# Even-layer input projection: last quarter of each weight tile multiplied in plain fp32 straight from the landing buffer, with the streaming semaphores recounted

A Trainium2 kernel in raw Bass, reviewed for correctness before it was run.

## The reference

~~~python
import math
import jax
import jax.numpy as jnp
from jax import lax
import numpy as np
D_MODEL = 2048
BATCH = 1
SEQ = 256
DEPTH = 2
DEC_BATCH = 8
DEC_SEQ = 1
PAST_LEN = 2048
PAGE_SIZE = 128
N_EVEN = (DEPTH + 1) // 2
N_ODD = DEPTH // 2
HEAD_DIM = 128
H_A = D_MODEL // (2 * HEAD_DIM)
DK_A = HEAD_DIM
DV_A = HEAD_DIM
H_B = D_MODEL // (2 * HEAD_DIM)
DH_B = HEAD_DIM
MOBA_BLOCK = 256
MOBA_TOPK = 3
MOBA_QCHUNK = 16
ROT_DIM = DH_B // 4
ROPE_THETA = 500000.0
H_C = 8
DK_C = D_MODEL // H_C
DV_C = D_MODEL // H_C
RET_THETA = 10000.0
SCAN_CHUNK = 64
D_FF = 256 * ((8 * D_MODEL // 3 + 255) // 256)
CONV_W = 3
EPS = 1e-6
A_W = H_A * DK_A
B_W = H_B * DH_B
EVEN_IN = 4 * A_W + 3 * B_W
ODD_IN = 2 * H_C * DK_C + 2 * H_C * DV_C
PAGES_PER_BLOCK = MOBA_BLOCK // PAGE_SIZE
kernel_name = 'hgrn2_moba_retention_convffn_step'
def rms_norm(x, g):
    x32 = x.astype(jnp.float32)
    y = x32 * lax.rsqrt(jnp.mean(x32 * x32, axis=-1, keepdims=True) + EPS)
    return (y * g.astype(jnp.float32)).astype(x.dtype)
def head_rms_norm(o, g):
    return o * lax.rsqrt(jnp.mean(o * o, axis=-1, keepdims=True) + EPS) * g.astype(jnp.float32)
def head_layer_norm(o, g):
    oc = o - jnp.mean(o, axis=-1, keepdims=True)
    return oc * lax.rsqrt(jnp.mean(oc * oc, axis=-1, keepdims=True) + EPS) * g.astype(jnp.float32)
def rope(x, pos, rot_dim, theta):
    half = rot_dim // 2
    inv = theta ** (-jnp.arange(half, dtype=jnp.float32) / half)
    ang = pos.astype(jnp.float32)[:, None] * inv[None, :]
    cos = jnp.cos(ang)[:, None, :]
    sin = jnp.sin(ang)[:, None, :]
    x32 = x.astype(jnp.float32)
    x1 = x32[..., :half]
    x2 = x32[..., half:rot_dim]
    out = jnp.concatenate([x1 * cos - x2 * sin, x2 * cos + x1 * sin, x32[..., rot_dim:]], axis=-1)
    return out.astype(x.dtype)
def gla_scan(q, k, v, logf, s0):
    B, H, T, _ = q.shape
    C = math.gcd(T, SCAN_CHUNK)
    n = T // C
    mask = jnp.tril(jnp.ones((C, C), dtype=bool))
    def split(a):
        return jnp.moveaxis(a.reshape(B, H, n, C, a.shape[-1]), 2, 0)
    def step(S, xs):
        qc, kc, vc, lc = xs
        b = jnp.cumsum(lc, axis=2)
        o_inter = jnp.einsum('bhcd,bhde->bhce', qc * jnp.exp(b), S)
        diff = b[:, :, :, None, :] - b[:, :, None, :, :]
        dec = jnp.exp(jnp.where(mask[:, :, None], diff, -jnp.inf))
        att = jnp.einsum('bhtd,bhsd,bhtsd->bhts', qc, kc, dec)
        o = o_inter + jnp.einsum('bhts,bhse->bhte', att, vc)
        bl = b[:, :, -1:, :]
        S = jnp.exp(bl[:, :, 0, :])[..., None] * S + jnp.einsum('bhsd,bhse->bhde', kc * jnp.exp(bl - b), vc)
        return S, o
    S, o = lax.scan(step, s0, (split(q), split(k), split(v), split(logf)))
    return jnp.moveaxis(o, 0, 2).reshape(B, H, T, -1), S
def retention_scan(q, k, v, s0):
    B, H, T, _ = q.shape
    C = math.gcd(T, SCAN_CHUNK)
    n = T // C
    lg = jnp.log(1.0 - 2.0 ** (-5.0 - jnp.arange(H, dtype=jnp.float32)))
    i = jnp.arange(C, dtype=jnp.float32)
    mask = jnp.tril(jnp.ones((C, C), dtype=bool))
    dmat = jnp.exp(jnp.where(mask, (i[:, None] - i[None, :]) * lg[:, None, None], -jnp.inf))
    inter = jnp.exp((i[None, :] + 1.0) * lg[:, None])
    state_dec = jnp.exp((C - 1.0 - i[None, :]) * lg[:, None])
    chunk_dec = jnp.exp(C * lg)
    def split(a):
        return jnp.moveaxis(a.reshape(B, H, n, C, a.shape[-1]), 2, 0)
    def step(S, xs):
        qc, kc, vc = xs
        att = jnp.einsum('bhtd,bhsd->bhts', qc, kc) * dmat
        o = jnp.einsum('bhts,bhse->bhte', att, vc) + jnp.einsum('bhtd,bhde->bhte', qc, S) * inter[:, :, None]
        S = chunk_dec[:, None, None] * S + jnp.einsum('bhsd,bhse->bhde', kc * state_dec[:, :, None], vc)
        return S, o
    S, o = lax.scan(step, s0, (split(q), split(k), split(v)))
    return jnp.moveaxis(o, 0, 2).reshape(B, H, T, -1), S
def moba_prompt(q, k, v):
    B, T, H, D = q.shape
    scale = D ** -0.5
    nb = -(-T // MOBA_BLOCK)
    tpad = nb * MOBA_BLOCK
    qh = jnp.moveaxis(q, 1, 2)
    pad = ((0, 0), (0, 0), (0, tpad - T), (0, 0))
    kb = jnp.pad(jnp.moveaxis(k, 1, 2), pad).reshape(B, H, nb, MOBA_BLOCK, D)
    vb = jnp.pad(jnp.moveaxis(v, 1, 2), pad).reshape(B, H, nb, MOBA_BLOCK, D)
    kmean = jnp.mean(kb.astype(jnp.float32), axis=3)
    qblk = jnp.arange(T) // MOBA_BLOCK
    kk = max(1, min(MOBA_TOPK, nb - 1))
    gate = jnp.einsum('bhtd,bhjd->bhtj', qh.astype(jnp.float32), kmean)
    gate = jnp.where(jnp.arange(nb)[None, :] < qblk[:, None], gate, -jnp.inf)
    _, idx = lax.top_k(gate, kk)
    valid = idx < qblk[:, None]
    qn = MOBA_QCHUNK
    n = T // qn
    bi = jnp.arange(B)[:, None, None, None]
    hi = jnp.arange(H)[None, :, None, None]
    def chunk(a):
        return jnp.moveaxis(a.reshape(B, H, n, qn, a.shape[-1]), 2, 0)
    def body(xs):
        qc, ic, okc, start = xs
        blk = start // MOBA_BLOCK
        k_own = lax.dynamic_index_in_dim(kb, blk, axis=2, keepdims=False)
        v_own = lax.dynamic_index_in_dim(vb, blk, axis=2, keepdims=False)
        tq = start + jnp.arange(qn)
        tk = blk * MOBA_BLOCK + jnp.arange(MOBA_BLOCK)
        s_own = jnp.einsum('bhqd,bhsd->bhqs', qc, k_own).astype(jnp.float32) * scale
        s_own = jnp.where(tk[None, :] <= tq[:, None], s_own, -jnp.inf)
        k_sel = kb[bi, hi, ic]
        v_sel = vb[bi, hi, ic]
        s_sel = jnp.einsum('bhqd,bhqksd->bhqks', qc, k_sel).astype(jnp.float32) * scale
        s_sel = jnp.where(okc[..., None], s_sel, -jnp.inf).reshape(B, H, qn, kk * MOBA_BLOCK)
        p = jax.nn.softmax(jnp.concatenate([s_sel, s_own], axis=-1), axis=-1).astype(v.dtype)
        p_sel = p[..., :kk * MOBA_BLOCK].reshape(B, H, qn, kk, MOBA_BLOCK)
        return (jnp.einsum('bhqks,bhqksd->bhqd', p_sel, v_sel)
                + jnp.einsum('bhqs,bhsd->bhqd', p[..., kk * MOBA_BLOCK:], v_own))
    starts = jnp.arange(n) * qn
    o = lax.map(body, (chunk(qh), chunk(idx), chunk(valid), starts))
    o = jnp.moveaxis(o, 0, 2).reshape(B, H, T, D)
    return jnp.moveaxis(o, 1, 2)
def gather_blocks(pool, li, page_table, blk_idx):
    B, T, H, kk = blk_idx.shape
    logical = blk_idx[..., None] * PAGES_PER_BLOCK + jnp.arange(PAGES_PER_BLOCK)
    phys = page_table[jnp.arange(B)[:, None, None, None, None], logical]
    rows = pool[li, phys[..., None], jnp.arange(PAGE_SIZE), jnp.arange(H)[:, None, None, None]]
    return rows.reshape(B, T, H, kk, MOBA_BLOCK, pool.shape[-1])
def moba_sample(q, k, v, cache_k, cache_v, li, page_table):
    DB, T, H, D = q.shape
    scale = D ** -0.5
    n_full = PAST_LEN // MOBA_BLOCK
    tail = PAST_LEN - n_full * MOBA_BLOCK
    k_past = cache_k[li, page_table].reshape(DB, PAST_LEN, H, D)
    if tail > 0:
        v_tail = cache_v[li, page_table[:, n_full * PAGES_PER_BLOCK:]].reshape(DB, tail, H, D)
        own_k = jnp.concatenate([k_past[:, n_full * MOBA_BLOCK:].astype(k.dtype), k], axis=1)
        own_v = jnp.concatenate([v_tail.astype(v.dtype), v], axis=1)
    else:
        own_k, own_v = k, v
    jk = jnp.arange(tail + T)
    own_mask = jk[None, :] <= tail + jnp.arange(T)[:, None]
    s_own = jnp.einsum('bthd,bshd->bths', q, own_k).astype(jnp.float32) * scale
    s_own = jnp.where(own_mask[:, None, :], s_own, -jnp.inf)
    if n_full > 0:
        kk = min(MOBA_TOPK, n_full)
        kmean = jnp.mean(k_past[:, :n_full * MOBA_BLOCK].astype(jnp.float32).reshape(DB, n_full, MOBA_BLOCK, H, D), axis=2)
        gate = jnp.einsum('bthd,bjhd->bthj', q.astype(jnp.float32), kmean)
        _, idx = lax.top_k(gate, kk)
        k_sel = gather_blocks(cache_k, li, page_table, idx).astype(q.dtype)
        v_sel = gather_blocks(cache_v, li, page_table, idx).astype(v.dtype)
        s_sel = jnp.einsum('bthd,bthksd->bthks', q, k_sel).astype(jnp.float32).reshape(DB, T, H, kk * MOBA_BLOCK) * scale
        p = jax.nn.softmax(jnp.concatenate([s_sel, s_own], axis=-1), axis=-1).astype(v.dtype)
        p_sel = p[..., :kk * MOBA_BLOCK].reshape(DB, T, H, kk, MOBA_BLOCK)
        return (jnp.einsum('bthks,bthksd->bthd', p_sel, v_sel)
                + jnp.einsum('bths,bshd->bthd', p[..., kk * MOBA_BLOCK:], own_v))
    p = jax.nn.softmax(s_own, axis=-1).astype(v.dtype)
    return jnp.einsum('bths,bshd->bthd', p, own_v)
def even_mix(h, pos, w_in, w_out, gn, lb, s0, attn):
    B, T, _ = h.shape
    z = h @ w_in
    qa, fa, ia, ga, qb, kb, vb = jnp.split(z, [A_W, 2 * A_W, 3 * A_W, 4 * A_W, 4 * A_W + B_W, 4 * A_W + 2 * B_W], axis=-1)
    def heads(a, nh):
        return jnp.moveaxis(a.reshape(B, T, nh, -1), 1, 2).astype(jnp.float32)
    lbh = lb.reshape(H_A, 1, DK_A)
    logf = jnp.logaddexp(jnp.log(lbh), jnp.log1p(-lbh) + jax.nn.log_sigmoid(heads(fa, H_A)))
    ka = -jnp.expm1(logf)
    va = jax.nn.silu(heads(ia, H_A))
    oa, S = gla_scan(heads(qa, H_A), ka, va, logf, s0.astype(jnp.float32))
    oa = head_rms_norm(oa, gn.reshape(H_A, 1, DV_A))
    oa = jnp.moveaxis(oa, 1, 2).reshape(B, T, A_W) * jax.nn.sigmoid(ga.astype(jnp.float32))
    qb = rope(qb.reshape(B, T, H_B, DH_B), pos, ROT_DIM, ROPE_THETA)
    kb = rope(kb.reshape(B, T, H_B, DH_B), pos, ROT_DIM, ROPE_THETA)
    vb = vb.reshape(B, T, H_B, DH_B)
    ob = attn(qb, kb, vb).reshape(B, T, B_W)
    y = jnp.concatenate([oa.astype(h.dtype), ob.astype(h.dtype)], axis=-1) @ w_out
    return y, S, kb, vb
def odd_mix(h, pos, w_in, w_out, gn, s0):
    B, T, _ = h.shape
    z = h @ w_in
    q, k, v, g = jnp.split(z, [H_C * DK_C, 2 * H_C * DK_C, 2 * H_C * DK_C + H_C * DV_C], axis=-1)
    q = rope(q.reshape(B, T, H_C, DK_C), pos, DK_C, RET_THETA)
    k = rope(k.reshape(B, T, H_C, DK_C), pos, DK_C, RET_THETA)
    v = v.reshape(B, T, H_C, DV_C)
    def heads(a):
        return jnp.moveaxis(a, 1, 2).astype(jnp.float32)
    o, S = retention_scan(heads(q), heads(k) * (DK_C ** -0.5), heads(v), s0.astype(jnp.float32))
    o = head_layer_norm(o, gn.reshape(H_C, 1, DV_C))
    o = jnp.moveaxis(o, 1, 2).reshape(B, T, H_C * DV_C) * jax.nn.silu(g.astype(jnp.float32))
    return o.astype(h.dtype) @ w_out, S
def conv_ffn(h, w_in, cw, cb, w_out, buf):
    T = h.shape[1]
    up = h @ w_in
    a, b = up[..., :D_FF], up[..., D_FF:]
    ap = jnp.concatenate([buf.astype(a.dtype), a], axis=1)
    conv = cb.astype(a.dtype)
    for j in range(CONV_W):
        conv = conv + cw[j] * ap[:, j:j + T]
    y = (jax.nn.silu(conv) * b) @ w_out
    return y, ap[:, T:]
def run_trunk(x, pos, attn, s_hgrn, s_ret, s_conv, weights):
    (lb_all, norm_mix, norm_ffn, norm_final, w_in_even, w_out_even, gn_hgrn,
     w_in_odd, w_out_odd, gn_ret, w_ffn_in, conv_w, conv_b, w_ffn_out) = weights
    new_k, new_v, new_h, new_r, new_c = [], [], [], [], []
    for l in range(DEPTH):
        h = rms_norm(x, norm_mix[l])
        if l % 2 == 0:
            e = l // 2
            def attn_e(q, k, v, e=e):
                return attn(e, q, k, v)
            y, S, k_rows, v_rows = even_mix(h, pos, w_in_even[e], w_out_even[e], gn_hgrn[e], lb_all[e], s_hgrn[e], attn_e)
            new_h.append(S)
            new_k.append(k_rows)
            new_v.append(v_rows)
        else:
            r = l // 2
            y, S = odd_mix(h, pos, w_in_odd[r], w_out_odd[r], gn_ret[r], s_ret[r])
            new_r.append(S)
        x = x + y.astype(x.dtype)
        h = rms_norm(x, norm_ffn[l])
        y, buf = conv_ffn(h, w_ffn_in[l], conv_w[l], conv_b[l], w_ffn_out[l], s_conv[l])
        x = x + y.astype(x.dtype)
        new_c.append(buf)
    return (rms_norm(x, norm_final), jnp.stack(new_k), jnp.stack(new_v),
            jnp.stack(new_h), jnp.stack(new_r), jnp.stack(new_c))
def setup_inputs(seed: int = 0) -> dict:
    key = jax.random.key(seed)
    ks = jax.random.split(key, 24)
    f32 = jnp.float32
    n_pages = PAST_LEN // PAGE_SIZE
    used = DEC_BATCH * n_pages
    n_pool = used + max(1, used // 4)
    def nrm(k, shape, s):
        return jax.random.normal(k, shape, f32) * s
    perm = jax.random.permutation(ks[0], n_pool)
    page_table = perm[:used].reshape(DEC_BATCH, n_pages).astype(jnp.int32)
    return {
        'x_prompt': nrm(ks[1], (BATCH, SEQ, D_MODEL), 1.0),
        'x_sample': nrm(ks[2], (DEC_BATCH, DEC_SEQ, D_MODEL), 1.0),
        'cache_k': nrm(ks[3], (N_EVEN, n_pool, PAGE_SIZE, H_B, DH_B), 1.0),
        'cache_v': nrm(ks[4], (N_EVEN, n_pool, PAGE_SIZE, H_B, DH_B), 1.0),
        'page_table': page_table,
        'state_hgrn': nrm(ks[5], (N_EVEN, DEC_BATCH, H_A, DK_A, DV_A), 0.5),
        'state_ret': nrm(ks[6], (N_ODD, DEC_BATCH, H_C, DK_C, DV_C), 1.0),
        'state_conv': nrm(ks[7], (DEPTH, DEC_BATCH, CONV_W - 1, D_FF), 1.0),
        'norm_mix': 1.0 + nrm(ks[8], (DEPTH, D_MODEL), 0.05),
        'norm_ffn': 1.0 + nrm(ks[9], (DEPTH, D_MODEL), 0.05),
        'norm_final': 1.0 + nrm(ks[10], (D_MODEL,), 0.05),
        'w_in_even': nrm(ks[11], (N_EVEN, D_MODEL, EVEN_IN), D_MODEL ** -0.5),
        'w_out_even': nrm(ks[12], (N_EVEN, A_W + B_W, D_MODEL), (A_W + B_W) ** -0.5),
        'gn_hgrn': 1.0 + nrm(ks[13], (N_EVEN, A_W), 0.05),
        'lb_hgrn': nrm(ks[14], (N_EVEN, A_W), 0.5),
        'w_in_odd': nrm(ks[15], (N_ODD, D_MODEL, ODD_IN), D_MODEL ** -0.5),
        'w_out_odd': nrm(ks[16], (N_ODD, H_C * DV_C, D_MODEL), (H_C * DV_C) ** -0.5),
        'gn_ret': 1.0 + nrm(ks[17], (N_ODD, H_C * DV_C), 0.05),
        'w_ffn_in': nrm(ks[18], (DEPTH, D_MODEL, 2 * D_FF), D_MODEL ** -0.5),
        'conv_w': nrm(ks[19], (DEPTH, CONV_W, D_FF), CONV_W ** -0.5),
        'conv_b': nrm(ks[20], (DEPTH, D_FF), 0.01),
        'w_ffn_out': nrm(ks[21], (DEPTH, D_FF, D_MODEL), D_FF ** -0.5),
    }
def reference(x_prompt, x_sample, cache_k, cache_v, page_table, state_hgrn, state_ret, state_conv,
              norm_mix, norm_ffn, norm_final, w_in_even, w_out_even, gn_hgrn, lb_hgrn,
              w_in_odd, w_out_odd, gn_ret, w_ffn_in, conv_w, conv_b, w_ffn_out):
    lb_cum = jnp.cumsum(jax.nn.softmax(lb_hgrn.astype(jnp.float32), axis=0), axis=0)
    lb_all = lb_cum - lb_cum[0:1]
    weights = (lb_all, norm_mix, norm_ffn, norm_final, w_in_even, w_out_even, gn_hgrn,
               w_in_odd, w_out_odd, gn_ret, w_ffn_in, conv_w, conv_b, w_ffn_out)
    bp, tp = x_prompt.shape[0], x_prompt.shape[1]
    ts = x_sample.shape[1]
    h0 = jnp.zeros((N_EVEN, bp, H_A, DK_A, DV_A), jnp.float32)
    r0 = jnp.zeros((N_ODD, bp, H_C, DK_C, DV_C), jnp.float32)
    c0 = jnp.zeros((DEPTH, bp, CONV_W - 1, D_FF), x_prompt.dtype)
    def attn_prompt(e, q, k, v):
        return moba_prompt(q, k, v)
    def attn_sample(e, q, k, v):
        return moba_sample(q, k, v, cache_k, cache_v, e, page_table)
    y_p, k_p, v_p, h_p, r_p, c_p = run_trunk(x_prompt, jnp.arange(tp), attn_prompt, h0, r0, c0, weights)
    y_s, k_s, v_s, h_s, r_s, c_s = run_trunk(x_sample, PAST_LEN + jnp.arange(ts), attn_sample,
                                             state_hgrn, state_ret, state_conv, weights)
    return (y_p, y_s, k_p, v_p, k_s, v_s, h_p, h_s, r_p, r_s, c_p, c_s)
_drawn_inputs = setup_inputs
def setup_inputs(seed=0):
    import zlib
    import numpy as np
    out = dict(_drawn_inputs(seed))
    spreads = {}
    factors = {'conv_b': 7.269}
    for name, (base, spread) in spreads.items():
        noise = np.random.default_rng([zlib.crc32(name.encode()), seed]).standard_normal(out[name].shape)
        drawn = base * np.exp(spread * noise) if base else spread * noise
        out[name] = jnp.asarray(drawn.astype(out[name].dtype))
    for name, factor in factors.items():
        out[name] = (out[name] * factor).astype(out[name].dtype)
    return out
~~~

## The kernel before

This version passed the check below.

Parts that the change does not touch are left out, as marked.

~~~python
from contextlib import ExitStack
import numpy as np
import concourse.bass as bass
from concourse import mybir
F32 = mybir.dt.float32
F32R = mybir.dt.float32r
I32 = mybir.dt.int32
ALU = mybir.AluOpType
ACT = mybir.ActivationFunctionType
AX_X = mybir.AxisListType.X
P = 128
SEQ, DEC = 256, 8
TOK = SEQ + DEC
D_MODEL, D_FF = 2048, 5632
MT = D_MODEL // P
FT = D_FF // P
HEADS = 8
PAGES = 16
PAGE = 128
BLOCKS = 8
TOPK = 3
CHUNK = 64
NCH = SEQ // CHUNK
LEVELS = 6
EPS = 1e-6
RK = 256
SLOTS = 8
UNIT = 4 * P
BIG = 1e30
CHUNKS = (16, 16, 12)
PAD = 2
CONV_COLS = PAD + SEQ + 3 * DEC
CONV_OUT = CONV_COLS - 2
V_MIX0, V_FFN0, V_MIX1, V_FFN1, V_FINAL = (MT * n for n in range(5))
V_GNH = 5 * MT
V_GNR = V_GNH + HEADS
V_CONV = V_GNR + 2 * HEADS
V_ALL = V_CONV + 2 * 4 * FT
Z_QB, Z_KB, Z_VB, Z_QA, Z_FA, Z_IA, Z_GA = (HEADS * n for n in range(7))
ZE = 7 * HEADS
Z_Q, Z_K, Z_V, Z_G = range(0, 8, 2)
ZH = 8
ZO = ZH * HEADS
# ... lines 44 to 59 left out
class Phase:
    def __init__(self, kind, weights, first, tiles, ktu, src, t0):
        self.kind, self.w, self.first, self.n, self.ktu, self.src, self.t0 = kind, weights, first, tiles, ktu, src, t0
        self.u0 = 4 * t0
    def end(self):
        return self.t0 + self.n
def hybrid_step(nc, x_in, vecs, conv_state, w_even_in, w_even_out, w_odd_in, w_odd_out, w_f0_in, w_f0_o0, w_f0_o1,
# ... lines 67 to 70 left out
    with ctx:
        def sb(name, shape, dt=F32, stack=ctx):
            return stack.enter_context(nc.sbuf_tensor(name, shape, dt))
        def sem(name):
            return ctx.enter_context(nc.semaphore(name))
# ... lines 76 to 79 left out
        with ExitStack() as part:
# ... lines 81 to 83 left out
            QE = sb("QE", [P, LEVELS, SEQ], F32, part)
# ... lines 85 to 105 left out
        with ExitStack() as part:
# ... lines 107 to 109 left out
            S = se("S", [P, DEC, PAGES, HEADS])
# ... lines 111 to 134 left out
            with ExitStack() as sub:
                G = sb("G", [P, DEC, BLOCKS, HEADS], F32, sub)
# ... lines 137 to 164 left out
        with ExitStack() as part:
            def sg_(name, shape, dt=F32):
                return sb(name, shape, dt, part)
            EL = sg_("EL", [P, LEVELS, SEQ])
            KE = sg_("KE", [P, LEVELS, SEQ])
# ... lines 170 to 201 left out
        with ExitStack() as part:
            def sf(name, shape, dt=F32):
                return sb(name, shape, dt, part)
            hB = (sf("hB_hi", [P, MT, TOK], F32R), sf("hB_lo", [P, MT, TOK], F32R))
            hid1 = (sf("hid1_hi", [P, MT, TOK], F32R), sf("hid1_lo", [P, MT, TOK], F32R))
# ... lines 207 to 214 left out
        st = [ctx.enter_context(nc.psum_tensor(f"stream{n}", [P, 512], F32)) for n in range(2)]
        m = [ctx.enter_context(nc.psum_tensor(f"mix{n}", [P, 512], F32)) for n in range(6)]
        phases = []
        def add(kind, w, first, tiles, ktu, src):
            phases.append(Phase(kind, w, first, tiles, ktu, src, phases[-1].end() if phases else 0))
            return phases[-1]
        E_IN = add("z_even", w_even_in, 0, ZE, 4, hA)
        E_OUT = add("out_norm_hB", w_even_out, 0, MT, 4, hA)
        def ffn(w_in, w_o, last):
            a = [add("ffn_hid1", w_in, 0, 2 * CHUNKS[0], 4, hB),
                 add("ffn_hA", w_in, 2 * CHUNKS[0], 2 * CHUNKS[1], 4, hB),
                 add("out", w_o[0], 0, MT, 4, hid1),
                 add("ffn_hid1", w_in, 2 * (CHUNKS[0] + CHUNKS[1]), 2 * CHUNKS[2], 4, hB),
                 add("out", w_o[1], 0, MT, 4, hA),
                 add(last, w_o[2], 0, MT, 3, hid1)]
            layer = 0 if w_in is w_f0_in else 1
            for p, pair0 in zip((a[0], a[1], a[3]), (0, CHUNKS[0], CHUNKS[0] + CHUNKS[1])):
                p.pair0, p.layer = pair0, layer
            for p, need in zip((a[2], a[4], a[5]), (CHUNKS[0], CHUNKS[0] + CHUNKS[1], FT)):
                p.need = need + FT * layer
            return a
        F0 = ffn(w_f0_in, (w_f0_o0, w_f0_o1, w_f0_o2), "out_norm_hA")
        O_IN = add("z_odd", w_odd_in, 0, ZO, 4, hA)
        O_OUT = add("out_norm_hB", w_odd_out, 0, MT, 4, mixed)
        F1 = ffn(w_f1_in, (w_f1_o0, w_f1_o1, w_f1_o2), "out_final")
        E_OUT.norm, F0[-1].norm, O_OUT.norm, F1[-1].norm = (1, V_FFN0), (2, V_MIX1), (3, V_FFN1), (4, V_FINAL)
        x_landed, vec_landed = [sem(f"x_landed{c}") for c in range(4)], sem("vec_landed")
        first_hi, first_lo, first_squares = sem("first_hi"), sem("first_lo"), sem("first_squares")
        const_landed = sem("const_landed")
        raw_landed = [sem(f"raw_landed{n}") for n in range(SLOTS // 2)]
        hi_done, lo_done, unit_used, tile_free = sem("hi_done"), sem("lo_done"), sem("unit_used"), sem("tile_free")
        consts_set = sem("consts_set")
        acc_cleared, norm_summed = sem("acc_cleared"), sem("norm_summed")
        NV = Steps(sem("norm_vector"), ["lo", "sum"])
        NA = Steps(sem("norm_scalar"), ["square", "hi"])
        IV = Steps(sem("root_vector"), ["var", "n1", "n2", "rstd"])
        IA = Steps(sem("root_scalar"), ["ln", "rough"])
        FV = Steps(sem("ffn_vector"), ["a_prompt", "c1", "c2", "c3", "u_prompt", "u_sample", "hid_lo"])
        FA = Steps(sem("ffn_scalar"), ["history", "new_p", "new_s", "silu", "hid_hi"])
        y_ready, y_stored = sem("y_ready"), sem("y_stored")
        ab_cleared = sem("ab_cleared")
        cst_landed, cout_stored = sem("cst_landed"), sem("cout_stored")
        RP = sem("rope_swapped")
        RV = Steps(sem("rope_vector"), ["cos", "sin", "add"])
# ... lines 259 to 263 left out
        def both(*names):
            return [f"{n}_{j}" for n in names for j in range(2)]
        BV = Steps(sem("attn_vector"), both("masked", "max0", "max1", "negmax", "recip", "p0", "p1", "o_lo"))
        BA = Steps(sem("attn_scalar"), both("q", "v", "v_rows", "exp0", "exp1", "pT", "o_hi"))
        BP = Steps(sem("attn_tensor"), both("scores", "v_turned", "p_turned", "o"))
        GV = Steps(sem("hgrn_gates_vector"),
                   ["ls", "mxf", "g1", "sg", "i1", "ir", "va", "cum", "dk"] + [f"d{l}{s}" for l in range(LEVELS) for s in "lr"] + ["kd"])
        GA = Steps(sem("hgrn_gates_scalar"), ["abs", "exp", "ln", "ka", "fg", "eg", "ei", "dke", "levels"])
        HV = Steps(sem("hgrn_vector"),
                   ["qe", "ke", "qdec", "vm", "qm", "pr0a", "pr0b", "att0", "pr1a", "pr1b", "att1", "s1", "s2", "s3", "s4"] + [f"sn{b}" for b in range(DEC)] + ["var", "n1", "n2", "rstd", "og", "gated", "o_lo"])
        HA = Steps(sem("hgrn_scalar"),
                   ["v_rows", "k_rows", "kv8", "ebl", "eb", "so8", "o_p", "o_s", "square", "lnv", "rough", "o_hi"])
        HP = Steps(sem("hgrn_tensor"),
                   ["v_turned", "k_turned", "t8", "lev0", "lev1", "U", "kv_a", "kv_b", "o", "so", "so_turned", "ssum"])
        h_s0_landed, h_stored = sem("h_s0_landed"), sem("h_stored")
        SVn = (["qk", "vs", "clear_cmp", "rank0"] + [f"{w}{i}" for i in range(BLOCKS) for w in (("gt", "ge", "add") if 0 < i < BLOCKS - 1 else (("ge", "add") if i == 0 else ("gt", "add")))]
               + ["keep", "minus", "bias", "tmax", "rmax", "diag", "mxa", "shift", "oshift", "tsum", "den", "rden", "p", "po"])
        SV = Steps(sem("sel_vector"), SVn)
        SA = Steps(sem("sel_scalar"), ["own", "G", "exp", "oexp"])
        SP_ = Steps(sem("sel_tensor"), ["own", "gates", "mxT", "mxb", "den"])
# ... lines 284 to 286 left out
        TV = Steps(sem("tail_vector"), ["pv", "sum", "lo"])
        TA = Steps(sem("tail_scalar"), ["hi"])
        QV = Steps(sem("ret_vector"),
                   [f"{w}{s}" for w in "qk" for s in ("a", "b", "x1", "c", "d", "x2")]
                   + ["att", "k0", "k1", "qm", "vm", "s0_0", "s0_1", "s0_2", "s0_3", "s1_0", "s1_1", "s1_2", "s1_3",
                      "mean", "oc", "var", "n1", "n2", "rstd", "og", "gated", "o_lo"])
        QA = Steps(sem("ret_scalar"), ["silu", "v_rows", "kv0", "kv1", "kv2", "kv3", "o_p", "sfin", "ro0", "ro1", "ro2", "ro3", "o_s", "square", "lnv", "rough", "o_hi"])
        QP = Steps(sem("ret_tensor"), ["v_turned", "att", "k_turned", "t8", "o", "sfin", "kv0_0", "kv0_1", "kv0_2", "kv0_3",
                                       "kv1_0", "kv1_1", "kv1_2", "kv1_3", "so", "so_turned", "ssum", "vsum"])
        r_s0_landed, r_s0_stored, r_sf_stored, dm_landed = sem("r_s0_landed"), sem("r_s0_stored"), sem("r_sf_stored"), sem("dm_landed")
        ret_cleared = sem("ret_cleared")
        XV, NFA = Steps(sem("final_sum"), ["sum"]), sem("final_square")
        consts = [(ident[:, :], c_ident), (eye8[:, :], c_eye8), (eye[:, :, :], c_eye), (cau[:, :], c_causal),
                  (ropeb[:, :, :], c_rope_b), (perm[:, :], c_perm)]
        N_CONST = len(consts)
        oc_landed = sem("odd_const_landed")
        hc_landed = sem("hgrn_const_landed")
        def tile(buf, t, a=0, b=TOK):
            return buf[:, bass.ds(t, 1), a:b].rearrange("p o n -> p (o n)")
        def col(t):
            return vec[:, bass.ds(t, 1)]
        ab_s = ab[:, PAD + SEQ:CONV_COLS].rearrange("p (b c) -> p b c", c=3)
        block = ctx.enter_context(nc.Block())
        @block.sync
        def _(sp):
            sp.sem_inc(h_stored, 1)
            sp.dma_start(vec[:, :], vecs).then_inc(vec_landed, 16)
            for c in range(4):
                sp.dma_start(x[:, 4 * c:4 * c + 4, :], x_in[:, 4 * c:4 * c + 4, :]).then_inc(x_landed[c], 16)
            def hgrn_states():
                sp.wait_ge(BV.sem, BV.before(HEADS // 2))
                sp.wait_ge(BP.sem, BP.before(HEADS // 2))
                sp.wait_ge(BA.sem, BA.before(HEADS // 2))
                sp.wait_ge(kv_stored, 32)
                sp.wait_ge(SV.sem, SV.at("vs"))
                with sp.Fori(0, HEADS) as h:
                    load = state_hgrn[:, bass.ds(h, 1), :, :].rearrange("b o d e -> d (b o) e")
                    sp.wait_ge(h_stored, 32 * h + 1)
                    sp.dma_start(S0[:, :, :], load).then_inc(h_s0_landed, 16)
                    sp.wait_ge(HV.sem, HV.at("s4", h))
                    sp.dma_start(hgrn_p_out[bass.ds(h, 1), :, :].rearrange("o d e -> d (o e)"), Sst[:, NCH - 1, :]).then_inc(h_stored, 16)
                    sp.wait_ge(HP.sem, HP.at("so", h))
                    sp.dma_start(hgrn_s_out[:, bass.ds(h, 1), :, :].rearrange("b o d e -> d (b o) e"), S0[:, :, :]).then_inc(h_stored, 16)
            def load_pair(p, i):
                for half in range(4):
                    n = p.ktu * P
                    row = i * 2 + (p.first + half // 2)
                    if not (isinstance(i, int) and p is phases[0] and i == 0):
                        row = row if isinstance(i, int) else sp.snap(row)
                        sp.wait_ge(lo_done, i * 8 + (p.u0 + 2 * half + 2 - SLOTS))
                    src = p.w[bass.ds(row, 1), half % 2, :, :].rearrange("o p (s n) -> p (o s) n", s=2)
                    sp.dma_start(raw[:, 2 * half:2 * half + 2, 0:n], src).then_inc(raw_landed[half], 16)
            for p in phases:
                peeled = p is E_IN or p is E_OUT
                if peeled:
                    load_pair(p, 0)
                if p is E_OUT:
                    hgrn_states()
                with sp.Fori(1 if peeled else 0, p.n // 2) as i:
                    load_pair(p, i)
            for c in range(4):
                sp.wait_ge(y_ready, 4 * c + 4)
                sp.dma_start(y_out[:, 4 * c:4 * c + 4, :], x[:, 4 * c:4 * c + 4, :]).then_inc(y_stored, 16)
            sp.wait_ge(y_stored, 64)
        @block.tensor
        def _(pe):
            mm, tr = nc.tensor.matmul, nc.tensor.transpose
            for steps in (BP, HP, SP_, QP):
                steps.start(pe)
            def stream_tile(p, i, j, last_k=None):
                bank = st[j][:, 0:TOK]
                if not (isinstance(i, int) and p.t0 + 2 * i + j < 2):
                    pe.wait_ge(tile_free, 2 * i + (p.t0 + j - 1))
                for k in range(4):
                    pe.wait_ge(lo_done, 8 * i + (p.u0 + 4 * j + k + 1))
                    for q in range(p.ktu):
                        kt, c = k * p.ktu + q, slice(q * P, (q + 1) * P)
                        hi, lo = whi[:, 4 * j + k, c], wlo[:, 4 * j + k, c]
                        first, last = kt == 0, kt == 4 * p.ktu - 1
                        if p is E_IN and isinstance(i, int) and i == 0 and j == 0:
                            pe.wait_ge(first_lo, kt + 1)
                        if last_k is not None and last:
                            pe.wait_ge(NV.sem, NV.at("lo", MT * last_k - 1))
                        mm(bank, hi, p.src[0][:, kt, :], start=first, stop=False)
                        mm(bank, hi, p.src[1][:, kt, :], start=False, stop=False)
                        ins = mm(bank, lo, p.src[0][:, kt, :], start=False, stop=last)
                    ins.then_inc(unit_used, 1)
            def stream(p, a, b):
                with pe.Fori(a, b) as i:
                    for j in range(2):
                        stream_tile(p, i, j)
            def norm_sum(n):
                if n < 4:
                    pe.wait_ge(NV.sem, NV.before(MT * n))
                    pe.wait_ge(NA.sem, NA.before(MT * n))
                else:
                    pe.wait_ge(XV.sem, XV.before(MT))
                mm(m[5][:, 0:TOK], ones[:, :], acc[:, :], start=True, stop=True).then_inc(norm_summed, 1)
            def stream_under_norm(p, n):
                pe.wait_ge(NV.sem, NV.before(MT * n - 1))
# ... lines 387 to 391 left out
            def rope(first, turn0):
                for half in range(2):
                    for t in range(4):
                        n = turn0 + 4 * half + t
                        if half:
                            pe.wait_ge(RV.sem, RV.at("sin", n - 4))
                        mm(m[t][0:32, 0:TOK], perm[:, :], ze[0:32, first + 4 * half + t, :], start=True, stop=True).then_inc(RP, 1)
            def attention_pair(i):
                banks = (m[0:4], m[4:6] + st)
# ... lines 401 to 557 left out
            def sample_out(d):
                for b in range(DEC):
                    c = 32 * (b % 4)
                    ins = mm(m[3][c:c + 8, 0:RK], rqm[:, d, b, :], R0[:, d, b, :], start=(b < 4 and d == 0),
                             stop=(b >= 4 and d == 1), tile_position=(0, c))
                return ins
            pe.wait_ge(consts_set, 1)
            pe.wait_ge(const_landed, 16 * N_CONST)
            for j in range(2):
                stream_tile(E_IN, 0, j)
                if j == 0:
                    pe.wait_ge(first_squares, 4)
                    for t in range(MT):
                        ins = mm(m[5][:, 0:TOK], ones[:, :], ze[:, t, :], start=(t == 0), stop=(t == MT - 1))
                    ins.then_inc(norm_summed, 1)
            stream(E_IN, 1, 4)
            pe.wait_ge(tile_free, HEADS)
            rope(Z_QB, 0)
            pe.wait_ge(RV.sem, RV.before(HEADS))
            for h in range(HEADS):
                ins = tr(m[4 + h // 4][0:8, (h % 4) * P:(h % 4 + 1) * P], ze[:, Z_QB + h, SEQ:TOK], ident[:, :])
            ins.then_inc(q8_turned, 1)
            def spread_query():
                for k in range(2):
                    ins = mm(m[4 + k][:, :], ones[0:8, :], qm8[:, k * 512:(k + 1) * 512], start=True, stop=True)
                ins.then_inc(q_spread, 1)
            pe.wait_ge(q_picked, 1)
            spread_query()
            for j in range(2):
                stream_tile(E_IN, 4, j)
            with pe.Fori(0, 7) as b:
                for c in range(3):
                    for j in range(2):
                        stream_tile(E_IN, b * 3 + (5 + c), j)
                    if c == 1:
                        pe.wait_ge(q_picked, b + 2)
                        pe.wait_ge(q_copied, b + 1)
                        spread_query()
            stream(E_IN, 26, 28)
            pe.wait_ge(tile_free, ZE)
            pe.wait_ge(q_copied, DEC)
# ... lines 599 to 658 left out
            for p in F1:
                if p.src is not hB:
                    pe.wait_ge(FV.sem, FV.before(p.need))
                if p is F1[0]:
                    stream_under_norm(p, 3)
                else:
                    stream(p, 0, p.n // 2)
            norm_sum(4)
        @block.scalar
        def _(act):
            A = nc.scalar.activation
            for steps in (NA, FA, BA, GA, HA, SA, TA, QA, IA):
                steps.start(act)
            for dst, src in consts:
                act.dma_start(dst, src).then_inc(const_landed, 16)
            def hi_tile(p, i, j):
                for k in range(4):
                    if k % 2 == 0:
                        act.wait_ge(raw_landed[2 * j + k // 2], 16 * i + 16 * (p.u0 // 8 + 1))
                    if not (isinstance(i, int) and p.u0 + 8 * i == 0):
                        act.wait_ge(unit_used, 8 * i + (p.u0 + 4 * j + k + 1 - SLOTS))
                    n = p.ktu * P
                    A(whi[:, 4 * j + k, 0:n], raw[:, 4 * j + k, 0:n], ACT.Copy).then_inc(hi_done, 1)
            def norm_tile(n, t, g, dst):
                act.wait_ge(NV.sem, t * 2 + NV.before(MT * (n - 1)))
                A(sq[:, :], tile(x, t), ACT.Square).then_inc(NA.sem, NA.one("square"))
                A(tile(dst[0], t), tile(x, t), ACT.Copy, scale=col(t + g)).then_inc(NA.sem, NA.one("hi"))
            def rough_root(n):
                act.wait_ge(IV.sem, IV.at("var", n))
                A(sq[:, :], var[:, :], ACT.Ln).then_inc(IA.sem, IA.one("ln"))
                act.wait_ge(IA.sem, IA.at("ln", n))
                A(rstd[:, :], sq[:, :], ACT.Exp, scale=-0.5).then_inc(IA.sem, IA.one("rough"))
            def evac(p, i, j):
                t = 2 * i + j
                if p.kind.startswith("out_"):
                    n, g = p.norm
                    act.wait_ge(tile_free, t + (p.t0 + 1))
                    if p.kind == "out_final":
                        act.wait_ge(XV.sem, XV.before(t))
                        A(sq[:, :], tile(x, t), ACT.Square).then_inc(NFA, 1)
                    else:
                        norm_tile(n, t, g, hB if p.kind == "out_norm_hB" else hA)
                elif p.kind.startswith("ffn") and j == 0:
                    pair = i + p.pair0
                    act.wait_ge(FV.sem, FV.before(pair + FT * p.layer))
                    A(ab_s[:, :, 0:2], tile(cst, pair, 0, 2 * DEC).rearrange("p (b c) -> p b c", c=2), ACT.Copy)\
                        .then_inc(FA.sem, FA.one("history"))
                elif p.kind.startswith("ffn"):
# ... lines 707 to 715 left out
                    act.wait_ge(FV.sem, FV.at("u_sample", turn))
                    A(tile(hid1[0] if p.kind == "ffn_hid1" else hA[0], i), ug[:, :], ACT.Copy).then_inc(FA.sem, FA.one("hid_hi"))
            def body(p):
                with act.Fori(0, p.n // 2 - 1) as i:
# ... lines 720 to 747 left out
            def hgrn_gates(h, par, piece):
                f = tile(ze, h + Z_FA)
                if piece == 0:
                    act.wait_ge(GV.sem, GV.before(h))
                    A(g1[:, :], f, ACT.Abs).then_inc(GA.sem, GA.one("abs"))
                    act.wait_ge(GA.sem, GA.at("abs", h))
                    A(g2[:, :], g1[:, :], ACT.Exp, scale=-1.0).then_inc(GA.sem, GA.one("exp"))
                    act.wait_ge(GA.sem, GA.at("exp", h))
                    A(g1[:, :], g2[:, :], ACT.Ln, bias=1.0).then_inc(GA.sem, GA.one("ln"))
                elif piece == 1:
                    act.wait_ge(GV.sem, GV.at("mxf", h))
                    A(ka[par][:, :], g2[:, :], ACT.Exp, scale=-1.0).then_inc(GA.sem, GA.one("ka"))
                    A(fg[par][:, :], lsg[:, SEQ:TOK], ACT.Exp).then_inc(GA.sem, GA.one("fg"))
                    A(sg[par][:, :], tile(ze, h + Z_GA), ACT.Exp, scale=-1.0).then_inc(GA.sem, GA.one("eg"))
                    A(va[par][:, :], tile(ze, h + Z_IA), ACT.Exp, scale=-1.0).then_inc(GA.sem, GA.one("ei"))
                else:
                    act.wait_ge(GV.sem, GV.at("dk", h))
# ... lines 765 to 769 left out
            def hgrn_head(h, par, ahead=True):
# ... lines 771 to 791 left out
                if ahead:
                    take_weights(h + 1)
                act.wait_ge(HV.sem, HV.at("var", h))
                A(t2[:, :], hvar[:, :], ACT.Ln).then_inc(HA.sem, HA.one("lnv"))
                act.wait_ge(HA.sem, HA.at("lnv", h))
                A(t1[:, :], t2[:, :], ACT.Exp, scale=-0.5).then_inc(HA.sem, HA.one("rough"))
                if ahead:
                    hgrn_gates(h + 1, 1 - par, 2)
# ... lines 800 to 807 left out
            def retention_stage(h, par, stage, more=True):
# ... lines 809 to 844 left out
                elif stage == 6:
                    act.wait_ge(QV.sem, QV.at("var", h))
                    A(r1[:, :], r2[:, :], ACT.Ln).then_inc(QA.sem, QA.one("lnv"))
                    act.wait_ge(QA.sem, QA.at("lnv", h))
                    A(qr[:, 0, :], r1[:, :], ACT.Exp, scale=-0.5).then_inc(QA.sem, QA.one("rough"))
                    if more:
                        act.wait_ge(r_s0_stored, 32 * h + 32)
                        load_states(h + 1)
                elif stage == 7:
                    act.wait_ge(r_sf_stored, 16 * h + 16)
                    act.wait_ge(QV.sem, QV.at("gated", h))
                    A(mixed[0][:, bass.ds(h * 2, 2), :], qr[:, :, :], ACT.Copy).then_inc(QA.sem, QA.one("o_hi"))
            act.wait_ge(vec_landed, 16)
            for c in range(4):
                act.wait_ge(x_landed[c], 16)
                for t in range(4 * c, 4 * c + 4):
                    A(hA[0][:, t, :], x[:, t, :], ACT.Copy, scale=vec[:, V_MIX0 + t:V_MIX0 + t + 1]).then_inc(first_hi, 1)
                if c == 0:
                    hi_tile(E_IN, 0, 0)
            for c in range(4):
                A(ze[:, 4 * c:4 * c + 4, :], x[:, 4 * c:4 * c + 4, :], ACT.Square).then_inc(first_squares, 1)
            hi_tile(E_IN, 0, 1)
            rough_root(0)
            act.wait_ge(const_landed, 16 * N_CONST)
            def pick_query(b):
                act.wait_ge(q_spread, b)
                A(qm8[:, :], qt8[:, :], ACT.Copy, scale=eye8[:, bass.ds(b, 1)]).then_inc(q_picked, 1)
            def copy_query(b):
                act.wait_ge(q_spread, b + 1)
                act.wait_ge(k_used, PAGES * b)
                for k in range(2):
                    ins = A(qbc[:, k * 512:(k + 1) * 512], m[4 + k][:, :], ACT.Copy)
                ins.then_inc(q_copied, 1)
            for i in range(1, 5):
                for j in range(2):
                    hi_tile(E_IN, i, j)
            act.wait_ge(q8_turned, 1)
            for k in range(2):
                ins = A(qt8[:, k * 512:(k + 1) * 512], m[4 + k][0:8, :], ACT.Copy)
# ... lines 884 to 887 left out
            with act.Fori(0, 7) as b:
                pick_query(b + 1)
                for c in range(3):
                    for j in range(2):
                        hi_tile(E_IN, b * 3 + (5 + c), j)
                copy_query(b + 1)
            for i in (26, 27):
                for j in range(2):
                    hi_tile(E_IN, i, j)
            act.wait_ge(RV.sem, RV.before(2 * HEADS))
            act.wait_ge(unit_used, 4 * ZE)
            with act.Fori(0, HEADS // 2) as i:
                attention_pair(i)
# ... lines 901 to 905 left out
            act.wait_ge(SV.sem, SV.at("oshift"))
            A(S[:, :, :, :], S[:, :, :, :], ACT.Exp, scale=P ** -0.5).then_inc(SA.sem, SA.one("exp"))
            A(po[:, :, :], po[:, :, :], ACT.Exp, scale=P ** -0.5).then_inc(SA.sem, SA.one("oexp"))
            act.wait_ge(SV.sem, SV.before(1))
            take_weights(0)
# ... lines 911 to 936 left out
            def project(h, s):
                if isinstance(h, int) and h == HEADS - 1 and s >= ZH - 2:
                    hi_tile(O_OUT, 0, s % 2)
                else:
                    hi_tile(O_IN, h * (ZH // 2) + (s // 2 + 1), s % 2)
            for s in range(ZH):
# ... lines 943 to 952 left out
            for s in range(ZH):
                retention_stage(HEADS - 1, 1, s, more=False)
            act.wait_ge(QV.sem, QV.before(HEADS))
            act.wait_ge(r_s0_stored, 32 * HEADS)
            act.wait_ge(r_sf_stored, 16 * HEADS)
            body(O_OUT)
            turn_over(O_OUT, F1[0])
            rough_root(3)
            for a, b in zip(F1, F1[1:] + [None]):
                if a is F1[0]:
                    act.wait_ge(cst_landed, 32)
                body(a)
                turn_over(a, b)
            rough_root(4)
        @block.vector
        def _(dve):
            v = nc.vector
            for steps in (NV, FV, RV, BV, GV, HV, SV, TV, QV, IV, XV):
                steps.start(dve)
            def lo_tile(p, i, j):
                for k in range(4):
                    dve.wait_ge(hi_done, 8 * i + (p.u0 + 4 * j + k + 1))
                    n = p.ktu * P
                    v.tensor_tensor(wlo[:, 4 * j + k, 0:n], raw[:, 4 * j + k, 0:n], whi[:, 4 * j + k, 0:n].bitcast(F32),
                                    ALU.subtract).then_inc(lo_done, 1)
            def clear_sum(n):
                dve.wait_ge(norm_summed, n)
                v.memset(acc[:, :], 0.0).then_inc(acc_cleared, 1)
            def norm_tile(n, t, g, dst):
                dve.wait_ge(NA.sem, t * 2 + NA.at("hi", MT * (n - 1)))
                v.scalar_tensor_tensor(out=tile(dst[1], t), in0=tile(x, t), scalar=col(t + g),
                                       in1=tile(dst[0], t).bitcast(F32), op0=ALU.mult, op1=ALU.subtract)\
                    .then_inc(NV.sem, NV.one("lo"))
                dve.wait_ge(NA.sem, t * 2 + NA.at("square", MT * (n - 1)))
                dve.wait_ge(NV.sem, t * 2 + NV.at("lo", MT * (n - 1)))
                v.tensor_tensor(acc[:, :], acc[:, :], sq[:, :], ALU.add).then_inc(NV.sem, NV.one("sum"))
            def norm_factor(n):
                dve.wait_ge(norm_summed, n + 1)
                v.tensor_scalar(var[:, :], m[5][:, 0:TOK], 1.0 / D_MODEL, EPS, ALU.mult, ALU.add).then_inc(IV.sem, IV.one("var"))
            def refine(root, square, a, b, count, steps, turn):
                v.scalar_tensor_tensor(out=a, in0=square, scalar=-0.5, in1=root, op0=ALU.mult, op1=ALU.mult)\
# ... lines 994 to 999 left out
            def norm_root(n):
                dve.wait_ge(IA.sem, IA.at("rough", n))
                refine(rstd[:, :], var[:, :], sq[:, :], root_tmp[:, :], IV, ("n1", "n2", "rstd"), n)
                dve.wait_ge(IV.sem, IV.at("rstd", n))
            def evac(p, i, j):
                t = 2 * i + j
                if not p.kind.startswith("ffn") or j == 0:
                    dve.wait_ge(unit_used, 4 * t + (p.u0 + 4))
                bank = st[j]
                if p.kind.startswith("z_"):
                    v.tensor_tensor(tile(ze if p.kind == "z_even" else zo, t), bank[:, 0:TOK], rstd[:, :], ALU.mult)\
                        .then_inc(tile_free, 1)
                elif p.kind.startswith("out"):
                    v.tensor_tensor(tile(x, t), bank[:, 0:TOK], tile(x, t), ALU.add).then_inc(tile_free, 1)
                    if p.kind == "out_final":
                        dve.wait_ge(NFA, t + 1)
                        dve.wait_ge(XV.sem, XV.before(t))
                        v.tensor_tensor(acc[:, :], acc[:, :], sq[:, :], ALU.add).then_inc(XV.sem, XV.one("sum"))
                    elif p.kind != "out":
                        n, g = p.norm
                        dve.wait_ge(tile_free, t + (p.t0 + 1))
                        norm_tile(n, t, g, hB if p.kind == "out_norm_hB" else hA)
                elif j == 0:
# ... lines 1023 to 1026 left out
                    v.tensor_tensor(ab[:, PAD:PAD + SEQ], bank[:, 0:SEQ], rstd[:, 0:SEQ], ALU.mult)\
                        .then_inc(FV.sem, FV.one("a_prompt"))
                    v.tensor_tensor(ab_s[:, :, 2], bank[:, SEQ:TOK], rstd[:, SEQ:TOK], ALU.mult).then_inc(tile_free, 1)
                    dve.wait_ge(FA.sem, FA.at("history", turn))
                    dve.wait_ge(tile_free, 2 * i + (p.t0 + 1))
# ... lines 1032 to 1039 left out
                else:
                    pair = i + p.pair0
                    turn = pair + FT * p.layer
                    dve.wait_ge(unit_used, 4 * t + (p.u0 + 4))
                    v.tensor_tensor(bt[:, :], bank[:, 0:TOK], rstd[:, :], ALU.mult).then_inc(tile_free, 1)
                    dve.wait_ge(FA.sem, FA.at("silu", turn))
                    dve.wait_ge(tile_free, 2 * i + (p.t0 + 2))
# ... lines 1047 to 1129 left out
            def hgrn_gates(h, par, piece):
# ... lines 1131 to 1147 left out
                else:
# ... lines 1149 to 1153 left out
                    for l in range(LEVELS):
                        B = 1 << l
# ... lines 1156 to 1162 left out
            def hgrn_head(h, par, ahead=True):
# ... lines 1164 to 1197 left out
                for b in range(DEC):
                    if b % 4 == 0:
                        dve.wait_ge(HP.sem, HP.at("kv_a" if b == 0 else "kv_b", h))
                    v.scalar_tensor_tensor(out=S0[:, b, :], in0=S0[:, b, :], scalar=fg[par][:, b:b + 1],
                                           in1=m[1 + b // 4][:, (b % 4) * P:(b % 4 + 1) * P], op0=ALU.mult, op1=ALU.add)\
# ... lines 1203 to 1207 left out
                dve.wait_ge(HP.sem, HP.at("ssum", h))
                v.tensor_scalar(hvar[:, :], m[0][:, 0:TOK], 1.0 / P, EPS, ALU.mult, ALU.add).then_inc(HV.sem, HV.one("var"))
                if ahead:
                    hgrn_gates(h + 1, 1 - par, 2)
# ... lines 1212 to 1276 left out
            def retention_stage(h, par, stage):
# ... lines 1278 to 1326 left out
                elif stage == 6:
                    dve.wait_ge(QP.sem, QP.at("vsum", h))
                    v.tensor_scalar(r2[:, :], m[2][:, 0:TOK], 1.0 / RK, EPS, ALU.mult, ALU.add).then_inc(QV.sem, QV.one("var"))
                    dve.wait_ge(QA.sem, QA.at("rough", h))
                    refine(qr[:, 0, :], r2[:, :], r1[:, :], qr[:, 1, :], QV, ("n1", "n2", "rstd"), h)
# ... lines 1332 to 1427 left out
            def project(h, par, s):
                if isinstance(h, int) and h == HEADS - 1 and s >= ZH - 2:
                    lo_tile(O_OUT, 0, s % 2)
                else:
                    lo_tile(O_IN, h * (ZH // 2) + (s // 2 + 1), s % 2)
                dve.wait_ge(unit_used, 4 * ZH * h + (O_IN.u0 + 4 * s + 4))
                v.tensor_tensor(zo[:, ZH * par + s, :], st[s % 2][:, 0:TOK], rstd[:, :], ALU.mult).then_inc(tile_free, 1)
            dve.wait_ge(unit_used, 4 * F0[-1].end())
            v.memset(rkv[:, :], 0.0).then_inc(ret_cleared, 1)
            v.memset(ro4[:, :], 0.0).then_inc(ret_cleared, 1)
# ... lines 1438 to 1471 left out
        def _(pool):
# ... lines 1473 to 1510 left out
            pool.wait_ge(FV.sem, FV.before(FT))
            pool.wait_ge(unit_used, 4 * F0[-1].end())
            for dst, src in ((ropec[:, :, :], c_rope_c), (sdec[:, :, :], c_sdec), (gam[:, :], c_gamma), (eye4[:, :], c_eye4), (pairs[:, :], c_pairs),
                             (reye[:, :, :], c_eye)):
# ... lines 1515 to 1523 left out
            pool.wait_ge(cout_stored, 32)
def _tiles(w, ktu):
    k, n = w.shape
    return np.ascontiguousarray(w.reshape(2, k // 256, P, n // P, P).transpose(3, 0, 2, 1, 4)).reshape(n // P, 2, P, 2 * ktu * P)
def _columns(a):
    return np.ascontiguousarray(a.reshape(-1, P).T)
def _constants():
    f = np.float32
    pos = np.concatenate([np.arange(SEQ), np.full(DEC, 2048)]).astype(f)
    def angles(half, theta):
        inv = f(theta) ** (-np.arange(half, dtype=f) / f(half))
        return (pos[None, :] * inv.astype(f)[:, None]).astype(f)
# ... lines 1536 to 1551 left out
    for l in range(LEVELS):
        B = 1 << l
# ... lines 1554 to 1561 left out
    eye4[(32 * np.arange(4)[:, None] + i[None, :8]).reshape(-1), np.tile(i[:8], 4)] = 1
# ... lines 1563 to 1571 left out
_OUTS = [("y_out", (P, MT, TOK)), ("kT_out", (P, HEADS, TOK)), ("vT_out", (P, HEADS, TOK)), ("hgrn_p_out", (HEADS, P, P)),
         ("hgrn_s_out", (DEC, HEADS, P, P)), ("ret_p_out", (HEADS, RK, RK)), ("ret_s_out", (DEC, HEADS, RK, RK)),
         ("conv_out", (2, P, FT, PAD + 2 * DEC))]
def _layout(inp):
# ... lines 1576 to 1583 left out
    A, B = 4 * HEADS * P, HEADS * P
# ... lines 1585 to 1601 left out
def kernel(**inputs):
# ... lines 1603 to 1607 left out
    aps = {k: nc.dram_tensor("in_" + k, a.shape, mybir.dt.from_np(a.dtype), kind="ExternalInput").ap() for k, a in arrays.items()}
    for k, shape in _OUTS:
        aps[k] = nc.dram_tensor("out_" + k, shape, F32, kind="ExternalOutput").ap()
# ... lines 1611 to 1623 left out
~~~

## The change

The weight stream splits every fp32 unit into a hi and a lo F32R part on ScalarE and VectorE, then spends three matmuls on each 128-column piece of it. In the `E_IN` phase, from pair 1 on, the fourth unit of each tile skips the split. TensorE multiplies `raw` directly with plain fp32 copies of the last four activation tiles, scaled by their `V_MIX0` columns and kept in the idle norm scratch `acc`, `sq`, `var` and `root_tmp`. This takes a quarter of the split work off ScalarE and VectorE in that phase. `hi_done` is recounted, `lo_done` keeps its old numbering, and buffer reuse for the plain units is gated on `unit_used`.

~~~diff
--- before.py
+++ after.py
@@ -238,8 +238,9 @@
         O_OUT = add("out_norm_hB", w_odd_out, 0, MT, 4, mixed)
         F1 = ffn(w_f1_in, (w_f1_o0, w_f1_o1, w_f1_o2), "out_final")
         E_OUT.norm, F0[-1].norm, O_OUT.norm, F1[-1].norm = (1, V_FFN0), (2, V_MIX1), (3, V_FFN1), (4, V_FINAL)
         x_landed, vec_landed = [sem(f"x_landed{c}") for c in range(4)], sem("vec_landed")
+        plain_ready = sem("plain_ready")
         first_hi, first_lo, first_squares = sem("first_hi"), sem("first_lo"), sem("first_squares")
         const_landed = sem("const_landed")
         raw_landed = [sem(f"raw_landed{n}") for n in range(SLOTS // 2)]
         hi_done, lo_done, unit_used, tile_free = sem("hi_done"), sem("lo_done"), sem("unit_used"), sem("tile_free")
@@ -302,8 +303,15 @@
         oc_landed = sem("odd_const_landed")
         hc_landed = sem("hgrn_const_landed")
         def tile(buf, t, a=0, b=TOK):
             return buf[:, bass.ds(t, 1), a:b].rearrange("p o n -> p (o n)")
+        def has_plain_unit(p, i):
+            return p is E_IN and not (isinstance(i, int) and i == 0)
+        plain = (acc, sq, var, root_tmp)
+        def hi_count(p, i, j, k):
+            if p is E_IN:
+                return k + 1 + 4 * j if isinstance(i, int) and i == 0 else 6 * i + (2 + 3 * j + k + 1)
+            return 8 * i + (p.u0 + 4 * j + k + 1 - (E_IN.n - 2))
         def col(t):
             return vec[:, bass.ds(t, 1)]
         ab_s = ab[:, PAD + SEQ:CONV_COLS].rearrange("p (b c) -> p b c", c=3)
         block = ctx.enter_context(nc.Block())
@@ -332,9 +340,10 @@
                     n = p.ktu * P
                     row = i * 2 + (p.first + half // 2)
                     if not (isinstance(i, int) and p is phases[0] and i == 0):
                         row = row if isinstance(i, int) else sp.snap(row)
-                        sp.wait_ge(lo_done, i * 8 + (p.u0 + 2 * half + 2 - SLOTS))
+                        plain = half % 2 == 1 and (p is E_IN or p is E_OUT and isinstance(i, int))
+                        sp.wait_ge(unit_used if plain else lo_done, i * 8 + (p.u0 + 2 * half + 2 - SLOTS))
                     src = p.w[bass.ds(row, 1), half % 2, :, :].rearrange("o p (s n) -> p (o s) n", s=2)
                     sp.dma_start(raw[:, 2 * half:2 * half + 2, 0:n], src).then_inc(raw_landed[half], 16)
             for p in phases:
                 peeled = p is E_IN or p is E_OUT
@@ -358,8 +367,13 @@
                 if not (isinstance(i, int) and p.t0 + 2 * i + j < 2):
                     pe.wait_ge(tile_free, 2 * i + (p.t0 + j - 1))
                 for k in range(4):
                     pe.wait_ge(lo_done, 8 * i + (p.u0 + 4 * j + k + 1))
+                    if has_plain_unit(p, i) and k == 3:
+                        for q in range(p.ktu):
+                            ins = mm(bank, raw[:, 4 * j + k, q * P:(q + 1) * P], plain[q][:, :], start=False, stop=(q == p.ktu - 1))
+                        ins.then_inc(unit_used, 1)
+                        continue
                     for q in range(p.ktu):
                         kt, c = k * p.ktu + q, slice(q * P, (q + 1) * P)
                         hi, lo = whi[:, 4 * j + k, c], wlo[:, 4 * j + k, c]
                         first, last = kt == 0, kt == 4 * p.ktu - 1
@@ -569,8 +583,9 @@
                     pe.wait_ge(first_squares, 4)
                     for t in range(MT):
                         ins = mm(m[5][:, 0:TOK], ones[:, :], ze[:, t, :], start=(t == 0), stop=(t == MT - 1))
                     ins.then_inc(norm_summed, 1)
+            pe.wait_ge(plain_ready, 4)
             stream(E_IN, 1, 4)
             pe.wait_ge(tile_free, HEADS)
             rope(Z_QB, 0)
             pe.wait_ge(RV.sem, RV.before(HEADS))
@@ -676,8 +691,10 @@
                     if k % 2 == 0:
                         act.wait_ge(raw_landed[2 * j + k // 2], 16 * i + 16 * (p.u0 // 8 + 1))
                     if not (isinstance(i, int) and p.u0 + 8 * i == 0):
                         act.wait_ge(unit_used, 8 * i + (p.u0 + 4 * j + k + 1 - SLOTS))
+                    if has_plain_unit(p, i) and k == 3:
+                        continue
                     n = p.ktu * P
                     A(whi[:, 4 * j + k, 0:n], raw[:, 4 * j + k, 0:n], ACT.Copy).then_inc(hi_done, 1)
             def norm_tile(n, t, g, dst):
                 act.wait_ge(NV.sem, t * 2 + NV.before(MT * (n - 1)))
@@ -864,8 +881,11 @@
             for c in range(4):
                 A(ze[:, 4 * c:4 * c + 4, :], x[:, 4 * c:4 * c + 4, :], ACT.Square).then_inc(first_squares, 1)
             hi_tile(E_IN, 0, 1)
             rough_root(0)
+            act.wait_ge(IV.sem, IV.before(1))
+            for q in range(4):
+                A(plain[q][:, :], x[:, MT - 4 + q, :], ACT.Copy, scale=vec[:, V_MIX0 + MT - 4 + q:V_MIX0 + MT - 3 + q]).then_inc(plain_ready, 1)
             act.wait_ge(const_landed, 16 * N_CONST)
             def pick_query(b):
                 act.wait_ge(q_spread, b)
                 A(qm8[:, :], qt8[:, :], ACT.Copy, scale=eye8[:, bass.ds(b, 1)]).then_inc(q_picked, 1)
@@ -970,9 +990,13 @@
             for steps in (NV, FV, RV, BV, GV, HV, SV, TV, QV, IV, XV):
                 steps.start(dve)
             def lo_tile(p, i, j):
                 for k in range(4):
-                    dve.wait_ge(hi_done, 8 * i + (p.u0 + 4 * j + k + 1))
+                    if has_plain_unit(p, i) and k == 3:
+                        dve.wait_ge(raw_landed[2 * j + 1], 16 * i + 16 * (p.u0 // 8 + 1))
+                        dve.sem_inc(lo_done, 1)
+                        continue
+                    dve.wait_ge(hi_done, hi_count(p, i, j, k))
                     n = p.ktu * P
                     v.tensor_tensor(wlo[:, 4 * j + k, 0:n], raw[:, 4 * j + k, 0:n], whi[:, 4 * j + k, 0:n].bitcast(F32),
                                     ALU.subtract).then_inc(lo_done, 1)
             def clear_sum(n):
~~~

## The check

The check is the build for the chip, then a run in the instruction-level simulator with its race detector on. The run must end, and the outputs must be finite and agree with the reference within bounds. The ways it can end:

A. it passes
B. a data race: two accesses to the same memory (SBUF, PSUM or DRAM) that nothing orders, a PSUM bank conflict among them
C. a semaphore race: a wait that different increments can meet, or an increment or clear that is not ordered with a wait and can change what the wait sees
D. deadlock or hang: instructions wait on each other for ever, whether the build finds the cycle, the simulator stops, or the run times out
E. NaN or inf turns up in an output or on the way
F. wrong values: finite, but they differ from the reference by more than the check allows
G. a read of memory that was never written or still holds another tile's data, or an access out of bounds
H. the build refuses the kernel: no space, an operand or instruction that the hardware rules do not allow, or a check of the builder such as low-precision accumulation
I. the chip stops the program with an error

## The review, before the run

**`lo_done`: completion order (least trust).** Until now every increment rode on a VectorE `tensor_tensor`, so the count meant that many finished splits. A plain unit now does `dve.sem_inc(lo_done, 1)`, a bare sequencer operation. Just before it comes the k=2 subtract that writes `wlo[:, 4 * j + 2]`.

The only wait between them is on `raw_landed[2*j+1]`. ScalarE had already waited on that same semaphore and value before producing the k=2 hi part, so VectorE passes at once. Nothing waits for the k=2 subtract to finish.

Take pair i=1, j=0, with `lo_done` at 8.
- The k=0 and k=1 subtracts bring it to 10.
- The k=2 subtract is dispatched over 512 fp32 columns.
- The `sem_inc` can then make it 11 while that subtract is still running.
- TensorE's wait for k=2 is `8*1 + 0 + 0 + 2 + 1 = 11`, so by the count alone either increment can meet it. On the wrong one, TensorE would read a `wlo` slot still being written, unless its `tile_free` wait already covers that subtract.

The Trainium skill's PSUM page says an increment on a sequencer-only instruction does not signal completion of earlier engine work. The kernel's same-engine waits elsewhere, such as the one on `NV.at("lo", ...)` before the `acc` add, also treat program order as weaker than completion. The pattern recurs for every tile of pairs 1 to 27. A TensorE wait on `raw_landed`, or a VectorE wait for the k=2 count before the increment, would close it.

**`hi_done` counts.** Pair 0 gives 8 and each later pair gives 6.
- `6*i + (2+3*j+k+1)` gives 9 at (1,0,0) and 12 at (1,1,0), both right.
- E_IN totals 8 + 27·6 = 170 against 224 units. The difference of 54 equals `E_IN.n - 2`. Safe.

**`raw` reuse.** TensorE now reads `raw`, so odd halves wait on `unit_used`.
- For half 1 the value is 8i+4−8, the previous pair's unit 3. For half 3 it is 8i, the whole previous pair.
- The peeled `E_OUT` load gets the same gate; its half 3 waits for 224.
- Even halves hold split units only and keep `lo_done`. Apart from the early increment, this is safe.

**`raw` arrival.** VectorE waits `16*i+16` on the half holding units 2 and 3. The next DMA on that semaphore cannot be issued until the unit is used. Safe.

**Deadlock.** ScalarE already waited on `unit_used` for each `whi` slot, so gating the load adds only dependencies on the preceding pair. `plain_ready` needs the first root, whose input sum TensorE issues between the two tiles of pair 0. TensorE waits for it after pair 0. This assumes the hidden VectorE code finishes the first root before pair 1's splits.

**Scratch buffers.** ScalarE waits `IV.before(1)`, after var, n1, n2 and rstd, so `sq`, `var` and `root_tmp` are free of the first root. `acc` depends on where the hidden `clear_sum(1)` call stands. If it came early in E_IN, it could race with the plain copy or leave `acc` dirty. Placed after the last E_IN evacuation it is safe, because that evacuation waits for the last `unit_used`. Whether these tiles serve as rope scratch is also hidden.

**Indices and accumulation.** k=3 with `ktu` 4 means tiles 12 to 15. `MT - 4 + q` and the `V_MIX0` columns match. The first F32R matmul has `start=True`, and the plain path sets `stop` on q=3. `p.ktu * P` = 512 stays in the slot.

**Dtypes and numerics.** `raw` and all four scratch tiles take part in fp32 work elsewhere, and fp32 matmul is already used for `ones` × `acc`. Precision should not fall. The `plain` assigned in `load_pair` is local to it and does not shadow the tuple used by TensorE.

Chances: A 32%, B 16%, C 42%, D 3%, E 1%, F 3%, G 1%, H 2%, I 0%.

Forecast: C.

## The result

The version failed with a semaphore race.

~~~text
SemaphoreRace: SP (I-15857) waits for semaphore $115 lo_done >= 10, which can be met by DVE (I-10141) (incremented it to 9), DVE (I-10145) (incremented it to 10) and also by DVE (I-10141) (incremented it to 9), DVE (I-10155) (incremented it to 12): on hardware the wait may pass after either.
~~~

## The repair

A later version passed the same check. Against the failing version:

~~~diff
--- before.py
+++ after.py
@@ -987,18 +987,19 @@
         @block.vector
         def _(dve):
             v = nc.vector
             for steps in (NV, FV, RV, BV, GV, HV, SV, TV, QV, IV, XV):
                 steps.start(dve)
             def lo_tile(p, i, j):
                 for k in range(4):
                     if has_plain_unit(p, i) and k == 3:
                         dve.wait_ge(raw_landed[2 * j + 1], 16 * i + 16 * (p.u0 // 8 + 1))
+                        dve.wait_ge(lo_done, 8 * i + (p.u0 + 4 * j + k))
                         dve.sem_inc(lo_done, 1)
                         continue
                     dve.wait_ge(hi_done, hi_count(p, i, j, k))
                     n = p.ktu * P
                     v.tensor_tensor(wlo[:, 4 * j + k, 0:n], raw[:, 4 * j + k, 0:n], whi[:, 4 * j + k, 0:n].bitcast(F32),
                                     ALU.subtract).then_inc(lo_done, 1)
             def clear_sum(n):
                 dve.wait_ge(norm_summed, n)
                 v.memset(acc[:, :], 0.0).then_inc(acc_cleared, 1)
~~~

## Why

**The fault.** In `lo_tile`, every `lo_done` increment used to ride on a VectorE subtract (`ALU.subtract).then_inc(lo_done, 1)`), so each one marked a finished split. For a plain unit the change puts a bare `dve.sem_inc(lo_done, 1)` in its place. Before it stands only `dve.wait_ge(raw_landed[2 * j + 1], ...)`.

That wait holds nothing back. ScalarE waits on the same semaphore and value before it makes the k=2 hi part, and VectorE has already waited on `hi_done` for that part. So no line makes the increment follow the completion of the subtracts issued just before it.

**The message, counted out.** Pair 0 has no plain unit and leaves `lo_done` at 8. In pair 1, j=0, the increments in code order are k=0 (to 9), k=1 (to 10), k=2 (to 11) and the plain unit's `sem_inc` (to 12). The message agrees: I-10141 took the count to 9, I-10145 to 10 and I-10155 to 12.

The waiter is SP in `load_pair`. Its wait is `i * 8 + (p.u0 + 2 * half + 2 - SLOTS)`. With i=2, half=0 that is 16 + 0 + 0 + 2 − 8 = 10. Half 0 still waits on `lo_done`, and the wait is meant to say that units 0 and 1 of pair 1 are split. It may be met by I-10141 and I-10145, as intended. It may also be met by I-10141 and I-10155, with the k=1 subtract still unfinished.

SP would then start loading pair 2 into `raw[:, 0:2]` while that subtract may still read `raw` slot 1. In the simulated run the increments came at 9, 10 and 12, so the checker objected to an order that was possible, not to one it saw do damage.

**Which instruction I-10155 is.** The message does not say. The earlier version carried all four increments on subtracts and passed, so two subtracts on VectorE are not themselves at issue. The repair touches only what precedes the `sem_inc`. Both point to I-10155 being the `sem_inc`.

**The repair.** It is one line: `dve.wait_ge(lo_done, 8 * i + (p.u0 + 4 * j + k))`, with k equal to 3. In pair 1, j=0 it waits for 11, the count reached only when all three subtracts of that tile have finished. The plain increment is then always the fourth. It can no longer help to meet a wait for 9, 10 or 11.

This cures the fault. The added wait creates the missing order, with increments that engine instructions carry. The repaired version passed the same check with nothing else changed. So the `hi_done` recount, the `unit_used` gating of odd halves, the reuse of `acc`, `sq`, `var` and `root_tmp`, and the plain matmuls were not at fault under this check.

**Not settled.** The tool printed one wait. No run shows TensorE's waits in `stream_tile` on the same semaphore (10 for k=1 and 11 for k=2 in pair 1, j=0) reported; by the code its `tile_free` wait, met by an evacuation that VectorE issues after that tile's subtracts, already covers them. What values an early pass would have given is not run.

## On a chip

Probably harmful: the Trainium skill's PSUM page says that a sequencer-only instruction waits only for earlier instructions to be dispatched, so its increment can fire while a subtract is in flight. By the code, SP could then overwrite `raw`, giving wrong products without an error. No chip run is shown, so how often the timing would open is unknown.

## The review in hindsight

The review named the cause and chose the right letter. What decided it was noticing that the increment had moved from a `tensor_tensor` to a bare `sem_inc`, and that the `raw_landed` wait before it was already met, so that "Nothing waits for the k=2 subtract to finish."

Its example is not the case reported and does not hold by the code: TensorE's `tile_free` wait, met by an evacuation that VectorE issues after the k=2 subtract, already covers it. It left only the k=2 subtract pending and took TensorE's wait for 11. The check reported SP's wait for 10, which needs k=1 unfinished as well. The `load_pair` formula at i=2, half=0 gives that 10. The review only touched it with "Apart from the early increment, this is safe."

One of its two remedies is unsupported. It said a TensorE wait on `raw_landed` would close the gap, but with the `sem_inc` left in place the count could still run ahead. Its other remedy, a VectorE wait for the k=2 count before the increment, is the repair that passed.

## What to carry to other kernels

When an increment moves from an engine instruction to a bare sequencer increment on a semaphore that other instructions also raise, ask what makes it come after their completion; program order on the same engine is not enough. Check every waiter on that semaphore, DMA reloads included, at each value the early increment could supply. Waiting for the count of the earlier completions before the bare increment restored the order here.
